# A change to a kernel

A Trainium2 kernel in Tile for eight cores. Each change is traced through the code before it is run; then its result is given, and at the end why.

## The inputs

From the reference program:

~~~python
D_MODEL = 1024
BATCH = 1
SEQ = 512
DEPTH = 1
D_PLE = 256
EPS = 1e-6
GLA_HEADS = 4
GLA_DK = 64
GLA_DV = 128
GLA_LOWRANK = 16
GLA_TAU = 16.0
GLA_CHUNK = 64
GLA_QK = GLA_HEADS * GLA_DK
GLA_V = GLA_HEADS * GLA_DV
CONV_WIDTH = D_MODEL // 2
CONV_K = 3
D_MIX = GLA_V + CONV_WIDTH
IN_SPLIT_SIZES = (GLA_QK, GLA_QK, GLA_V, GLA_V, GLA_LOWRANK, CONV_WIDTH, CONV_WIDTH, CONV_WIDTH)
D_IN = sum(IN_SPLIT_SIZES)
IN_SPLIT_POINTS = tuple(int(c) for c in np.cumsum(IN_SPLIT_SIZES)[:-1])
N_GROUPS = 4
EXPERTS_PER_GROUP = 4
N_EXPERTS = N_GROUPS * EXPERTS_PER_GROUP
TOP_K = 2
D_EXPERT = D_MODEL // 2
kernel_name = "hymba_gla_shortconv_hiermoe_ple"
_drawn_inputs = setup_float32
def setup_float32(seed: int = 0) -> dict:
    key = jax.random.key(0)
    ks = jax.random.split(key, 24)
    f32 = jnp.float32
    def nrm(k, shape, scale):
        return jax.random.normal(k, shape, f32) * scale
    def gain(k, shape):
        return 1.0 + 0.02 * jax.random.normal(k, shape, f32)
    L = DEPTH
    return {
        "x": nrm(ks[0], (BATCH, SEQ, D_MODEL), 1.0),
        "p": nrm(ks[1], (DEPTH, BATCH, SEQ, D_PLE), 1.0),
        "g_mix": gain(ks[2], (L, D_MODEL)),
        "w_in": nrm(ks[3], (L, D_MODEL, D_IN), D_MODEL ** -0.5),
        "w_gla_gate": nrm(ks[4], (L, GLA_LOWRANK, GLA_QK), GLA_LOWRANK ** -0.5),
        "b_gla_gate": nrm(ks[5], (L, GLA_QK), 0.1),
        "g_gla_out": gain(ks[6], (L, GLA_DV)),
        "w_conv": nrm(ks[7], (L, CONV_K, CONV_WIDTH), CONV_K ** -0.5),
        "w_out": nrm(ks[8], (L, D_MIX, D_MODEL), D_MIX ** -0.5),
        "g_moe": gain(ks[9], (L, D_MODEL)),
        "w_group": nrm(ks[10], (L, D_MODEL, N_GROUPS), D_MODEL ** -0.5),
        "b_group": nrm(ks[11], (L, N_GROUPS), 0.01),
        "w_router": nrm(ks[12], (L, D_MODEL, N_EXPERTS), D_MODEL ** -0.5),
        "b_router": nrm(ks[13], (L, N_EXPERTS), 0.01),
        "w_exp_gate": nrm(ks[14], (L, N_EXPERTS, D_MODEL, D_EXPERT), D_MODEL ** -0.5),
        "w_exp_up": nrm(ks[15], (L, N_EXPERTS, D_MODEL, D_EXPERT), D_MODEL ** -0.5),
        "w_exp_down": nrm(ks[16], (L, N_EXPERTS, D_EXPERT, D_MODEL), D_EXPERT ** -0.5),
        "g_ple": gain(ks[17], (L, D_MODEL)),
        "w_ple_gate": nrm(ks[18], (L, D_MODEL, D_MODEL), D_MODEL ** -0.5),
        "w_ple_proj": nrm(ks[19], (L, D_PLE, D_MODEL), D_PLE ** -0.5),
        "g_final": gain(ks[20], (D_MODEL,)),
    }
def setup_float32(seed=0):
    import zlib
    import numpy as np
    out = dict(_drawn_inputs(seed))
    spreads = {}
    factors = {'b_gla_gate': 2.73,
     'g_gla_out': 5.081,
     'g_moe': 3.58,
     'b_group': 4.377,
     'b_router': 8.0,
     'g_ple': 8.0,
     'g_final': 2.952}
    for name, (base, spread) in spreads.items():
        noise = np.random.default_rng([zlib.crc32(name.encode()), seed]).standard_normal(out[name].shape)
        drawn = base * np.exp(spread * noise) if base else spread * noise
        out[name] = __import__('jax').numpy.asarray(drawn.astype(out[name].dtype))
    for name, factor in factors.items():
        out[name] = (out[name] * factor).astype(out[name].dtype)
    return out
def setup_inputs():
    return {k: jnp.asarray(v).astype(jnp.bfloat16) for k, v in setup_float32(0).items()}
~~~

## The kernel

This version passes the check below. Parts that the changes do not touch are left out, as marked.

~~~python
import math
from concourse import bass, mybir
F32 = mybir.dt.float32
BF16 = mybir.dt.bfloat16
I32 = mybir.dt.int32
ALU = mybir.AluOpType
ACT = mybir.ActivationFunctionType
AX = mybir.AxisListType
GROUPS = [list(range(8))]
EPS = 1e-6
CAP = 128
def input_shard_spec():
    eight = ("core_a", "core_b", "hbm")
    return {
        "w_exp_gate": (None, eight, None, None),
        "w_exp_up": (None, eight, None, None),
        "w_exp_down": (None, eight, None, None),
    }
def kernel(tc, ins, outs):
    nc = tc.nc
    V, S, G, T, SP = nc.vector, nc.scalar, nc.gpsimd, nc.tensor, nc.sync
    out = outs[0][0]
    with tc.sbuf_pool(name="sb", bufs=1) as sb, tc.sbuf_pool(name="wk", bufs=2) as wk, \
            tc.psum_pool(name="pt", bufs=2) as pt, tc.psum_pool(name="pm", bufs=4) as pm, \
            tc.psum_pool(name="ps", bufs=1) as psm, tc.psum_pool(name="pw", bufs=1) as pw:
        shared = {"hall": "t8a", "allf": "t8a", "wcub": "t8b", "ob": "t8b", "ovf": "wout", "hh": "t4a", "xg": "t4a",
                  "hl": "t4b", "yy": "t4b"}
        def tile(shape, dt, name):
            return sb.tile(shape, dt, name=name, tag=shared.get(name, name))
        def mmt(dt=F32, cols=512):
            return pm.tile([128, cols], dt, name="mm", tag="mm")
        def mst(dt=F32, cols=512):
            return psm.tile([128, cols], dt, name="ms", tag="ms")
        def after(ins_, before, why="order"):
            tc.add_manual_dep(ins_.ins, before.ins.name, NOSYNC, reason=why)
        def trt(dt=BF16, cols=1024):
            return pt.tile([128, cols], dt, name="tr", tag="tr")
        NOSYNC = mybir.DependencyInfo(mybir.DependencyClass.NoSync, mybir.DependencyReason.DATA)
        wa = tile([128, 8, 32], BF16, "wa")
        V.memset(wa[:], 0.0)
        ones = tile([128, 128], BF16, "ones")
        V.memset(ones[:], 1.0)
        hot = tile([128, 512], BF16, "hot")
        V.memset(hot[:], 0.0)
        scrap = pw.tile([128, 512], F32, name="scrap")
        def warm(n, after=None):
            for _ in range(n):
                w = T.matmul(scrap[:], lhsT=ones[:], rhs=hot[:], start=True, stop=True)
                if after is not None:
                    tc.add_manual_dep(w.ins, after.ins.name, NOSYNC, reason="in the wait behind this one")
            return w
        with tc.high_priority():
            spid = SP.partition_id()
            vpid = V.partition_id()
        S.preload_act_table_set("natural_log_exp_and_others")
        w0 = warm(6)
        x_dram = ins["x"][0]
        w_in = ins["w_in"][0].rearrange("(k p) f -> p k f", p=128)
        rows = tile([24, 128], BF16, "rows")
        rows2 = tile([5, 128], BF16, "rows2")
        S.dma_start(out=rows[0:8, :], in_=ins["g_mix"][0].rearrange("(k p) -> k p", p=128))
        S.dma_start(out=wa[:, :, 0:16], in_=w_in[:, :, 1536:1552])
        S.dma_start(out=rows[8:16, :], in_=ins["g_moe"][0].rearrange("(k p) -> k p", p=128))
        S.dma_start(out=rows[16:24, :], in_=ins["g_ple"][0].rearrange("(k p) -> k p", p=128))
        head_s = SP.snap(spid // 2, min_val=0, max_val=3)
        half_s = SP.snap(spid % 2, min_val=0, max_val=1)
        xt = tile([128, 2, 1024], BF16, "xt")
        for m in range(2):
            SP.dma_start(out=xt[:, m], in_=x_dram[bass.ds(half_s * 256 + m * 128, 128), :])
        wkq = tile([128, 8, 128], BF16, "wkq")
        wvg = tile([128, 8, 256], BF16, "wvg")
        wcub = tile([128, 3, 8, 128], BF16, "wcub")
        wgate = tile([16, 64], BF16, "wgate")
        xh = tile([16, 128], BF16, "xh")
        SP.dma_start(out=wkq[:, :, 0:64], in_=w_in[:, :, bass.ds(256 + head_s * 64, 64)])
        SP.dma_start(out=wkq[:, :, 64:128], in_=w_in[:, :, bass.ds(head_s * 64, 64)])
        SP.dma_start(out=wcub[:, 0], in_=w_in[:, :, bass.ds(2064 + head_s * 128, 128)])
        SP.dma_start(out=xh[:], in_=x_dram[bass.ds(half_s * 254, 2), :].rearrange("t (k p) -> (t k) p", p=128))
        SP.dma_start(out=wcub[:, 1], in_=w_in[:, :, bass.ds(2576 + head_s * 128, 128)])
        SP.dma_start(out=wgate[:], in_=ins["w_gla_gate"][0][:, bass.ds(head_s * 64, 64)])
        SP.dma_start(out=rows2[0:3, :], in_=ins["w_conv"][0][:, bass.ds(head_s * 128, 128)])
        SP.dma_start(out=rows2[3:4, :].rearrange("a (d f) -> a d f", d=2),
                     in_=ins["b_gla_gate"][0:1, bass.ds(head_s * 64, 64)].unsqueeze(1).broadcast_to([1, 2, 64]))
        SP.dma_start(out=rows2[4:5, :], in_=ins["g_gla_out"][0:1, :])
        SP.dma_start(out=wcub[:, 2], in_=w_in[:, :, bass.ds(1552 + head_s * 128, 128)])
        SP.dma_start(out=wvg[:, :, 0:128], in_=w_in[:, :, bass.ds(512 + head_s * 128, 128)])
        SP.dma_start(out=wvg[:, :, 128:256], in_=w_in[:, :, bass.ds(1024 + head_s * 128, 128)])
        xown = tile([128, 512], BF16, "xown")
        pown = tile([64, 256], BF16, "pown")
        wrt = tile([128, 8, 20], BF16, "wrt")
        brt = tile([64, 20], BF16, "brt")
        gated = {}
        def load(event, dst, src):
            gated.setdefault(event, []).append(SP.dma_start(out=dst, in_=src))
        def fire(event, ins_):
            for d in gated.pop(event, ()):
                tc.add_manual_dep(d.ins, ins_.ins.name,
                                  mybir.DependencyInfo(mybir.DependencyClass.Sync, mybir.DependencyReason.DATA),
                                  reason="keep the DMA queues free for the exchange")
        wout = tile([128, 8, 1024], BF16, "wout")
        wo_src = ins["w_out"][0].rearrange("(k p) f -> p k f", p=128)
        gfin = tile([128, 512], BF16, "gfin")
        wpp = tile([128, 2, 1024], BF16, "wpp")
        wg = tile([128, 2, 8, 512], BF16, "wg")
        wu = tile([128, 2, 8, 512], BF16, "wu")
        wd = tile([128, 2, 4, 1024], BF16, "wd")
        wpg = tile([128, 8, 1024], BF16, "wpg")
        wg_src = [ins["w_exp_gate"][0, e].rearrange("(k p) f -> p k f", p=128) for e in range(2)]
        wu_src = [ins["w_exp_up"][0, e].rearrange("(k p) f -> p k f", p=128) for e in range(2)]
        wd_src = [ins["w_exp_down"][0, e].rearrange("(k p) f -> p k f", p=128) for e in range(2)]
        for c in (2, 3, 0, 1):
            SP.dma_start(out=wout[:, 2 * c:2 * c + 2], in_=wo_src[:, 2 * c:2 * c + 2])
        for b in range(2):
            src = bass.ds(b * 256 + spid * 32, 32)
# ... lines 115 to 121 left out
        SP.dma_start(out=wrt[:, :, 4:20], in_=ins["w_router"][0].rearrange("(k p) f -> p k f", p=128))
        load("state", wg[:, 0, 0:4], wg_src[0][:, 0:4])
        load("state", wg[:, 0, 4:8], wg_src[0][:, 4:8])
        load("y", wu[:, 0, 0:4], wu_src[0][:, 0:4])
        load("y", wu[:, 0, 4:8], wu_src[0][:, 4:8])
        load("y", wg[:, 1, 0:4], wg_src[1][:, 0:4])
        load("y", wg[:, 1, 4:8], wg_src[1][:, 4:8])
        load("comb", wu[:, 1], wu_src[1])
        load("comb", wd[:, 0], wd_src[0])
        load("comb", wd[:, 1], wd_src[1])
        load("comb", wpp[:], ins["w_ple_proj"][0].rearrange("(k p) f -> p k f", p=128))
        load("comb", wpg[:], ins["w_ple_gate"][0].rearrange("(k p) f -> p k f", p=128))
        for h in range(2):
            load("comb", gfin[h * 64:(h + 1) * 64, :],
                 ins["g_final"][h * 512:(h + 1) * 512].unsqueeze(0).broadcast_to([64, 512]))
        half_v = V.snap(vpid % 2, min_val=0, max_val=1)
        peer_v = V.snap((vpid // 2) * 2, min_val=0, max_val=6)
        idb = tile([128, 128], BF16, "idb")
        G.affine_select(out=idb[:], in_=ones[:], pattern=[[-1, 128]], compare_op=ALU.is_equal,
                        fill=0.0, base=0, channel_multiplier=1)
        idf = tile([128, 128], F32, "idf")
        V.tensor_copy(idf[:], idb[:])
        mhalf = tile([128, 2], F32, "mhalf")
        G.memset(mhalf[:], -0.5)
        onesq = tile([128, 128], F32, "onesq")
        G.memset(onesq[:], 1.0)
        spread = tile([16, 4, 32], BF16, "spread")
        G.tensor_copy(spread[:], idb[0:16, 0:32].unsqueeze(1).broadcast_to([16, 4, 32]))
        causal = tile([128, 128], BF16, "causal")
        G.affine_select(out=causal[:], in_=ones[:], pattern=[[1, 128]], compare_op=ALU.is_ge,
                        fill=0.0, base=0, channel_multiplier=-1)
        sgn = tile([128, 1], F32, "sgn")
        G.memset(sgn[0:64, :], -1.0 / 16)
        G.memset(sgn[64:128, :], 1.0 / 16)
        halfm = tile([128, 2], F32, "halfm")
        G.memset(halfm[:, 0:1], 0.0)
        G.memset(halfm[:, 1:2], 1.0)
        hm = tile([128, 1], F32, "hm")
        V.tensor_copy(hm[:], halfm[:, bass.ds(half_v, 1)])
        strict = tile([128, 128], BF16, "strict")
        G.affine_select(out=strict[:], in_=ones[:], pattern=[[1, 128]], compare_op=ALU.is_gt,
                        fill=0.0, base=0, channel_multiplier=-1)
        iota = tile([128, 128], BF16, "iota")
        G.iota(iota[:], pattern=[[1, 128]], base=0, channel_multiplier=0,
               allow_small_or_imprecise_dtypes=True)
        eps_o = tile([128, 1], F32, "eps_o")
        G.memset(eps_o[:], 128 * EPS)
        eps_d = tile([128, 1], F32, "eps_d")
        G.memset(eps_d[:], EPS)
        def rsqrt(dst, src, eps):
            V.tensor_scalar(dst, src, eps, None, ALU.add)
            G.tensor_tensor(dst, dst, mhalf[:, 0:dst.shape[1]], ALU.pow)
        def rsqrt_act(dst, src, eps, scale=1.0):
            S.activation(dst, src, ACT.Ln, bias=eps[:], scale=scale)
            return S.activation(dst, dst, ACT.Exp, scale=-0.5)
        cps = mst(BF16, 1024)
        one = T.transpose(cps[:, 0:24], rows[:], idb[0:24, 0:24])
        after(one, w0)
        w0 = warm(2, one)
        cols = tile([128, 29], F32, "cols")
        V.tensor_copy(cols[:, 0:24], cps[:, 0:24])
        gmix, gmoe, gple = cols[:, 0:8], cols[:, 8:16], cols[:, 16:24]
        wcv, bz = cols[:, 24:27], cols[:, 27:28]
        gout = tile([128, 1], F32, "gout")
        rt = tile([128, 2], F32, "rt")
        sq0 = wk.tile([128, 1024], BF16, name="sq")
        S.activation(sq0[:], xt[:, 0], ACT.Square, accum_out=rt[:, 0:1])
        sq1 = wk.tile([128, 1024], BF16, name="sq")
        V.scalar_tensor_tensor(sq1[:], xt[:, 1], 1.0, xt[:, 1], ALU.mult, ALU.mult, accum_out=rt[:, 1:2])
        hh = tile([128, 8, 258], BF16, "hh")
        hl = tile([128, 8, 258], BF16, "hl")
        tpv = [trt()[:].rearrange("p (k t) -> p k t", k=4) for q in range(2)]
        order = [q * 4 + k for k in range(4) for q in range(2)]
        for m in range(2):
            for kk in order:
                one = T.transpose(tpv[kk // 4][:, kk % 4, m * 128:(m + 1) * 128],
                                  xt[:, m, kk * 128:(kk + 1) * 128], idb[:])
                if m == 0 and kk < 2:
                    after(one, w0)
        for kk in order:
            S.activation(hh[:, kk, 2:258], tpv[kk // 4][:, kk % 4], ACT.Copy, scale=gmix[:, kk:kk + 1])
            lo = V.scalar_tensor_tensor(hl[:, kk, 2:258], tpv[kk // 4][:, kk % 4], gmix[:, kk:kk + 1], hh[:, kk, 2:258],
                                   ALU.mult, ALU.subtract)
            if kk == order[2]:
                mid_lo = lo
        hx = (hh, hl)
        tph = mst(BF16, 1024)
        T.transpose(tph[:, 0:16], xh[:], idb[0:16, 0:16])
        xhf = tile([128, 2, 8], F32, "xhf")
        one = V.tensor_copy(xhf[:], tph[:, 0:16].rearrange("p (t k) -> p t k", t=2))
        xhq = tile([128, 2, 8], F32, "xhq")
        G.tensor_tensor(xhq[:], xhf[:], xhf[:], ALU.mult)
        G.tensor_tensor(xhf[:], xhf[:], gmix.unsqueeze(1).broadcast_to([128, 2, 8]), ALU.mult)
        G.tensor_copy(hh[:, :, 0:2].rearrange("p k t -> p t k"), xhf[:])
        G.tensor_tensor(hl[:, :, 0:2].rearrange("p k t -> p t k"), xhf[:],
                        hh[:, :, 0:2].rearrange("p k t -> p t k"), ALU.subtract)
        after(V.tensor_scalar(rt[:], rt[:], 1024 * EPS, None, ALU.add), mid_lo)
        G.tensor_tensor(rt[:], rt[:], mhalf[:], ALU.pow)
        V.tensor_scalar(rt[:], rt[:], 32.0, None, ALU.mult)
        dg = tile([128, 2, 128], F32, "dg")
        prb = mst()
        for m in range(2):
            V.tensor_scalar(dg[:, m], idf[:], rt[:, m:m + 1], None, ALU.mult)
            T.matmul(prb[:, m * 128:(m + 1) * 128], lhsT=onesq[:], rhs=dg[:, m], start=True, stop=True)
        rB = tile([128, 258], F32, "rB")
        S.copy(rB[:, 2:258], prb[:, 0:256])
        pwg = mst()
        T.matmul(pwg[:, 0:128], lhsT=spread[:].rearrange("a c k -> a (c k)"),
                 rhs=wgate[:].unsqueeze(1).broadcast_to([16, 2, 64]), start=True, stop=True)
        wgf = tile([128, 128], F32, "wgf")
        V.tensor_copy(wgf[:], pwg[:, 0:128])
        tpr = mst(BF16, 1024)
        T.transpose(tpr[:, 0:5], rows2[:], idb[0:5, 0:5])
        V.tensor_copy(cols[:, 24:29], tpr[:, 0:5])
        V.tensor_scalar(gout[:], cols[:, 28:29], math.sqrt(128.0), None, ALU.mult)
        pa, pkq = mmt(), mmt()
        pc = [mmt(), mmt()]
        def step(t, i, kk, parts):
            first, last = t == 0 and i == 0, t == 1 and i == 7
            if "a" in parts:
                g = kk // 2
                T.matmul(pa[g * 32:(g + 1) * 32, 0:256], lhsT=wa[:, kk], rhs=hx[t][:, kk, 2:258],
                         start=(t == 0 and kk % 2 == 0), stop=(t == 1 and kk % 2 == 1), tile_position=(0, g * 32))
            if "k" in parts:
                T.matmul(pkq[:, 0:256], lhsT=wkq[:, kk], rhs=hx[t][:, kk, 2:258], start=first, stop=last)
            for n, part in enumerate("cu"):
                if part in parts:
                    T.matmul(pc[n][:, 0:258], lhsT=wcub[:, n, kk], rhs=hx[t][:, kk, 0:258], start=first, stop=last)
        for i in range(4):
            step(0, i, order[i], "k")
        for i in range(4, 8):
            step(0, i, order[i], "k")
            for c in (2 * i - 8, 2 * i - 7):
                step(0, c, order[c], "c")
        for i, kk in enumerate(order):
            step(0, i, kk, "u")
        for t in range(2):
            for i, kk in enumerate(order):
                step(t, i, kk, "a")
        for i, kk in enumerate(order):
            step(1, i, kk, "k")
        aT = tile([128, 256], F32, "aT")
        V.tensor_tensor(aT[:], pa[:, 0:256], rB[:, 2:258], ALU.mult)
        pz = trt(F32, 512)
        T.matmul(pz[:, 0:256], lhsT=wgf[:], rhs=aT[:], start=True, stop=True)
        for i, kk in enumerate(order):
            step(1, i, kk, "cu")
        prh = mst()
        T.matmul(prh[:, 0:16], lhsT=onesq[:], rhs=xhq[:].rearrange("p t k -> p (t k)"), start=True, stop=True)
        rh2 = tile([128, 2], F32, "rh2")
        V.tensor_reduce(out=rh2[:], in_=prh[:, 0:16].rearrange("p (t k) -> p t k", t=2), axis=AX.X, op=ALU.add)
        rsqrt(rh2[:], rh2[:], 1024 * EPS)
        V.tensor_scalar(rB[:, 0:2], rh2[:], 32.0, hm[:], ALU.mult, ALU.mult)
        kq = tile([128, 4, 64], F32, "kq")
        V.tensor_tensor(kq[:].rearrange("p n t -> p (n t)"), pkq[:, 0:256], rB[:, 2:258], ALU.mult)
        pb = mmt()
        n = 0
        for t in range(2):
            for k in range(8):
                T.matmul(pb[:, 0:256], lhsT=wcub[:, 2, k], rhs=hx[t][:, k, 2:258], start=(n == 0), stop=(n == 15))
                n += 1
        pc.append(pb)
# ... lines 284 to 325 left out
        with tc.collective(replica_groups=GROUPS, shared_outs=[every[:], ryc[:], ryg[:]], sems=3) as cc:
# ... lines 327 to 341 left out
            inc = cc.remote_dma_broadcast_einops(
                ryc[:], yc[:].rearrange("p c (s i) -> p c s i", i=32), remote_sem=cc.sems[1],
                rearrange="R p c S i -> S p R c i")
            cc.wait_inc(cc.sems[1], inc, acquire=[ryc[:]])
            vg = tile([128, 2, 256], F32, "vg")
            v, gg = vg[:, :, 0:128], vg[:, :, 128:256]
# ... lines 348 to 387 left out
            inc = cc.remote_dma_broadcast_einops(every[:], pay[:], remote_sem=cc.sems[0], repeat="R p f -> S p R f")
            cc.wait_inc(cc.sems[0], inc, acquire=[every[:]])
            po = [mmt() for m in range(2)]
            for m in range(2):
# ... lines 392 to 395 left out
            C2 = [slice(0, 256), slice(256, 512)]
            def outproj(ry, steps):
                rya = ry[:].rearrange("p (a b) c i -> p a b c i", b=2)
                for n in steps:
                    g, l, a = (1, 0)[n // 8], n // 4 % 2, n % 4
                    for h in range(2):
                        for b in range(2):
                            o = h * 64 + b * 32
                            for c in range(2):
                                T.matmul(px[c][o:o + 32, 0:256], lhsT=rya[:, a, b, l, :], tile_position=(0, o),
                                         rhs=wout[:, g * 4 + a, h * 512 + c * 256:h * 512 + (c + 1) * 256],
                                         start=(n == 0), stop=(n == 15))
# ... lines 408 to 441 left out
            inc = cc.remote_dma_broadcast_einops(
                ryg[:], yg[:].rearrange("p c (s i) -> p c s i", i=32), remote_sem=cc.sems[2],
                rearrange="R p c S i -> S p R c i")
            cc.wait_inc(cc.sems[2], inc, acquire=[ryg[:]])
        pair = tile([128, 128], F32, "pair")
        one = G.tensor_tensor(pair[:, 0:64], idf[:, 0:64], idf[:, 64:128], ALU.add)
        G.tensor_copy(pair[:, 64:128], pair[:, 0:64])
        fold = tile([128, 4, 64], BF16, "fold")
        G.memset(fold[:], 0.0)
        fold16 = tile([128, 16], F32, "fold16")
        one = V.tensor_reduce(out=fold16[:], in_=idf[:].rearrange("p (r i) -> p i r", i=16), axis=AX.X, op=ALU.add)
# ... lines 453 to 456 left out
        x1 = tile([128, 512], F32, "x1")
# ... lines 458 to 461 left out
        for c in range(2):
            V.tensor_tensor(x1[:, C2[c]], px[c][:, 0:256], xown[:, C2[c]], ALU.add)
            sq = wk.tile([128, 1024], BF16, name="sq")
# ... lines 465 to 475 left out
        S.activation(hs[:, C2[0]], x1[:, C2[0]], ACT.Copy, scale=r1[:])
        V.tensor_scalar(hs[:, C2[1]], x1[:, C2[1]], r1[:], None, ALU.mult)
        hall = tile([128, 4, 1024], BF16, "hall")
        def route():
            plg = mmt()
            for h in range(2):
                for c in range(4):
                    last = T.matmul(plg[0:64, 0:20], lhsT=x1T[:, c, h * 64:(h + 1) * 64], rhs=wrf[:, h * 4 + c],
                             start=(h == 0 and c == 0), stop=(h == 1 and c == 3))
            warm(8, last)
            lg = tile([64, 20], F32, "lg")
            V.scalar_tensor_tensor(lg[:], plg[0:64, 0:20], r1[0:64, :], brt[:], ALU.mult, ALU.add)
            gm = tile([64, 1], F32, "gm")
            V.tensor_reduce(out=gm[:], in_=lg[:, 0:4], axis=AX.X, op=ALU.max)
            pen = tile([64, 4], F32, "pen")
            V.tensor_scalar(pen[:], lg[:, 0:4], gm[:], -1e30, ALU.is_lt, ALU.mult)
            ml = tile([64, 16], F32, "ml")
            V.tensor_tensor(ml[:].rearrange("p (g e) -> p g e", e=4), lg[:, 4:20].rearrange("p (g e) -> p g e", e=4),
                            pen[:].unsqueeze(2).broadcast_to([64, 4, 4]), ALU.add)
            top = tile([64, 8], F32, "top")
            V.max(top[:], ml[:])
            gd = tile([64, 20], F32, "gd")
            V.tensor_scalar(gd[:, 0:4], lg[:, 0:4], gm[:], None, ALU.subtract)
            V.tensor_scalar(gd[:, 4:20], ml[:], top[:, 0:1], None, ALU.subtract)
            ge = tile([64, 20], F32, "ge")
            last_exp = S.activation(ge[:], gd[:], ACT.Exp)
            gsum = tile([64, 2], F32, "gsum")
            V.tensor_reduce(out=gsum[:, 0:1], in_=ge[:, 0:4], axis=AX.X, op=ALU.add)
            comb = tile([64, 16], F32, "comb")
            V.scalar_tensor_tensor(comb[:], ml[:], top[:, 1:2], ge[:, 4:20], ALU.is_ge, ALU.mult, accum_out=gsum[:, 1:2])
            den = tile([64, 1], F32, "den")
            V.tensor_tensor(den[:], gsum[:, 0:1], gsum[:, 1:2], ALU.mult)
            V.reciprocal(den[:], den[:])
            fire("comb", V.tensor_scalar(comb[:], comb[:], den[:], None, ALU.mult))
            pre = S.preload_act_table_set("silu_and_others")
            tc.add_manual_dep(pre.ins, last_exp.ins.name,
                              mybir.DependencyInfo(mybir.DependencyClass.NoSync, mybir.DependencyReason.DATA),
                              reason="after the last exponential of the routing")
            return comb
        cmb = tile([128, 4, 2], F32, "cmb")
        with tc.collective(replica_groups=GROUPS, shared_outs=[hall[:], cmb[:]], sems=2) as cc:
            rh, rc = cc.sems
            inc = 0
            for h in range(2):
                inc += cc.remote_dma_broadcast_einops(
                    hall[:, :, h * 512:(h + 1) * 512], hs[h * 64:(h + 1) * 64, :], remote_sem=rh,
                    repeat="R (j i) d -> S (R i) j d", sizes={"j": 4, "i": 16})
            comb = route()
            incc = cc.remote_dma_broadcast_einops(
                cmb[:], comb[:], remote_sem=rc,
                rearrange="R (j i) (S e) -> S (R i) j e", sizes={"j": 4, "i": 16, "e": 2})
            cc.wait_inc(rc, incc, acquire=[cmb[:]])
            cc.wait_inc(rh, inc, acquire=[hall[:]])
        selz = tile([128, 14], BF16, "selz")
        G.memset(selz[:, 0:6], 0.0)
        sel = selz[:, 6:14]
        cmbf = cmb[:].rearrange("p j e -> p (j e)")
        V.tensor_scalar(sel, cmbf, 0.0, None, ALU.is_gt)
        ppos = mmt()
        T.matmul(ppos[:, 0:8], lhsT=strict[:], rhs=sel, start=True, stop=False)
        for j in range(1, 4):
            T.matmul(ppos[:, 0:8], lhsT=ones[:], rhs=selz[:, 6 - 2 * j:14 - 2 * j], start=False, stop=(j == 3))
        pcnt = mmt()
        for j in range(4):
            T.matmul(pcnt[:, 0:2], lhsT=ones[:], rhs=sel[:, 2 * j:2 * j + 2], start=(j == 0), stop=(j == 3))
        off = tile([128, 8], F32, "off")
        V.tensor_scalar(off[:], cmbf, 0.0, 4096.0, ALU.is_le, ALU.mult)
        pos = tile([128, 8], F32, "pos")
        V.tensor_tensor(pos[:], ppos[:, 0:8], off[:], ALU.add)
        cnt = tile([1, 1], I32, "cnt")
        V.tensor_reduce(out=cnt[:], in_=pcnt[0:1, 0:2], axis=AX.X, op=ALU.max)
        ob = tile([128, 4, 1024], BF16, "ob")
        def experts(r, PT, yy):
            po_ = pos
            if r:
                po_ = tile([128, 8], F32, f"pos{r}")
                V.tensor_scalar(po_[:], pos[:], float(-CAP * r), None, ALU.add)
            P = tile([128, 4, 2, 128], BF16, "P")
            Pw = tile([128, 4, 2, 128], BF16, "Pw")
            for j in range(4):
                for e in range(2):
                    V.tensor_scalar(P[:, j, e], iota[:], po_[:, 2 * j + e:2 * j + e + 1], None, ALU.is_equal)
            for j in range(4):
                for e in range(2):
                    G.tensor_scalar(Pw[:, j, e], iota[:], po_[:, 2 * j + e:2 * j + e + 1],
                                    cmb[:, j, e:e + 1], ALU.is_equal, ALU.mult)
            xg = tile([128, 8, 2, 128], BF16, "xg")
            for k in range(8):
                q = mmt()
                for j in range(4):
                    T.matmul(q[:, 0:256], lhsT=hall[:, j, k * 128:(k + 1) * 128],
                             rhs=P[:, j].rearrange("p e s -> p (e s)"), start=(j == 0), stop=(j == 3))
                d = xg[:, k].rearrange("p e s -> p (e s)")
                if k % 2 == 0:
                    S.activation(d, q[:, 0:256], ACT.Copy, scale=gmoe[:, k:k + 1])
                else:
                    V.tensor_scalar(d, q[:, 0:256], gmoe[:, k:k + 1], None, ALU.mult)
            hid = tile([128, 2, 4, 128], BF16, "hid")
            for e in range(2):
                for f in range(4):
                    fs = slice(f * 128, (f + 1) * 128)
                    qg = mmt()
                    qu = mmt()
                    for k in range(8):
                        T.matmul(qg[:, 0:128], lhsT=wg[:, e, k, fs], rhs=xg[:, k, e], start=(k == 0), stop=(k == 7))
                    for k in range(8):
                        T.matmul(qu[:, 0:128], lhsT=wu[:, e, k, fs], rhs=xg[:, k, e], start=(k == 0), stop=(k == 7))
                    sg = wk.tile([128, 128], F32, name="sg")
                    S.activation(sg[:], qg[:, 0:128], ACT.Silu)
                    V.tensor_tensor(hid[:, e, f], sg[:], qu[:, 0:128], ALU.mult)
            for e in range(2):
                tq = trt()
                for j in range(4):
                    T.transpose(tq[:, j * 128:(j + 1) * 128], Pw[:, j, e], idb[:])
                V.tensor_copy(PT[e], tq[:, 0:512])
            for e in range(2):
                for h in range(2):
                    q = mmt()
                    for f in range(4):
                        T.matmul(q[:], lhsT=hid[:, e, f], rhs=wd[:, e, f, h * 512:(h + 1) * 512],
                                 start=(f == 0), stop=(f == 3))
                    if h == 0:
                        S.copy(yy[e][:, 0:512], q[:])
                    else:
                        last = V.tensor_copy(yy[e][:, 512:1024], q[:])
            return last
        def scatter(j, PT, yy, on_pool):
            for h in range(2):
                q = mmt()
                for e in range(2):
                    T.matmul(q[:], lhsT=PT[e][:, j * 128:(j + 1) * 128], rhs=yy[e][:, h * 512:(h + 1) * 512],
                             start=(e == 0), stop=(e == 1))
                d = ob[:, j, h * 512:(h + 1) * 512]
                if h == 0 and on_pool:
                    part = wk.tile([128, 512], BF16, name="part")
                    S.copy(part[:], q[:])
                    G.tensor_tensor(d, part[:], d, ALU.add)
                else:
                    last = V.tensor_tensor(d, q[:], d, ALU.add)
            return last
        def fold_gain(kk, behind, on_act=False):
            if on_act:
                one = S.activation(wpg[:, kk], wpg[:, kk], ACT.Copy, scale=gple[:, kk:kk + 1])
            else:
                one = V.tensor_scalar(wpg[:, kk], wpg[:, kk], gple[:, kk:kk + 1], None, ALU.mult)
                after(one, behind)
        yy0 = tile([128, 2, 1024], BF16, "yy")
        PT0 = tile([128, 2, 512], BF16, "PT")
        G.memset(ob[:], 0.0)
        last = experts(0, [PT0[:, e] for e in range(2)], [yy0[:, e] for e in range(2)])
        nmax = nc.values_load(cnt[0:1, 0:1], min_val=0, max_val=512)
        with tc.If(nmax > CAP):
            ovf = tile([128, 8, 1024], BF16, "ovf")
            for r in range(1, 4):
                PTr, yyr = [ovf[:, 2 + e, 0:512] for e in range(2)], [ovf[:, e] for e in range(2)]
                experts(r, PTr, yyr)
                for j in range(4):
                    scatter(j, PTr, yyr, False)
        rj = [tile([128, 1024], BF16, f"rj{j}") for j in range(4)]
        with tc.collective(replica_groups=GROUPS, shared_outs=[t[:] for t in rj], sems=4) as cc:
            incs = []
            for j in range(4):
                last = scatter(j, [PT0[:, e] for e in range(2)], [yy0[:, e] for e in range(2)], j < 3)
                incs.append(cc.remote_dma_broadcast_einops(
                    rj[j][:], ob[:, j], remote_sem=cc.sems[j], rearrange="R (S i) f -> S (R i) f", sizes={"i": 16}))
            for j in range(4):
                cc.wait_inc(cc.sems[j], incs[j], acquire=[rj[j][:]])
        for kk in range(8):
            fold_gain(kk, last, kk > 5)
        ppp = mmt()
        for k in range(2):
            for h in range(2):
                T.matmul(ppp[h * 64:(h + 1) * 64, :], lhsT=pT[:, k], rhs=wpp[:, k, h * 512:(h + 1) * 512],
                         start=(k == 0), stop=(k == 1))
        pph = tile([128, 512], F32, "pph")
        S.activation(pph[:], ppp[:], ACT.Copy, scale=0.5)
        px2 = [mmt(), mmt()]
        for c in range(2):
            for h in range(2):
                T.matmul(px2[c][h * 64:(h + 1) * 64, 0:256], lhsT=idf[:, h * 64:(h + 1) * 64], rhs=x1[:, C2[c]],
                         start=True, stop=False)
        for j in range(4):
            for c in range(2):
                for h in range(2):
                    T.matmul(px2[c][h * 64:(h + 1) * 64, 0:256], lhsT=fold[:, j],
                             rhs=rj[j][:, h * 512 + c * 256:h * 512 + (c + 1) * 256], start=False, stop=(j == 3))
        x2b = tile([128, 512], BF16, "x2b")
        S.copy(x2b[:, C2[0]], px2[0][:, 0:256])
        V.tensor_copy(x2b[:, C2[1]], px2[1][:, 0:256])
        x2T = tile([128, 4, 128], BF16, "x2T")
        for c in range(2):
            t2 = trt()
            for i in range(2):
                T.transpose(t2[:, i * 128:(i + 1) * 128], x2b[:, c * 256 + i * 128:c * 256 + (i + 1) * 128], idb[:])
            if c == 0:
                S.copy(x2T[:, 0:2], t2[:, 0:256].rearrange("p (c n) -> p c n", c=2))
            else:
                V.tensor_copy(x2T[:, 2:4], t2[:, 0:256].rearrange("p (c n) -> p c n", c=2))
        ss2 = tile([128, 2], F32, "ss2")
        for c in range(2):
            sq = wk.tile([128, 1024], BF16, name="sq")
            S.activation(sq[:, 0:256], px2[c][:, 0:256], ACT.Square, accum_out=ss2[:, c:c + 1])
        pr2 = trt(F32, 512)
        for c in range(2):
            T.matmul(pr2[:, 0:1], lhsT=pair[:], rhs=ss2[:, c:c + 1], start=(c == 0), stop=(c == 1))
        r2s = tile([128, 1], F32, "r2s")
        V.tensor_scalar(r2s[:], pr2[:, 0:1], 1024 * EPS, 1.0 / 256, ALU.add, ALU.mult)
        G.tensor_tensor(r2s[:], r2s[:], mhalf[:, 0:1], ALU.pow)
        th = tile([128, 512], F32, "th")
# ... lines 685 to 687 left out
        for c in range(2):
            pgt = mmt()
            for kk in range(8):
                for h in range(2):
                    T.matmul(pgt[h * 64:(h + 1) * 64, 0:256], lhsT=x2T[:, kk % 4, (kk // 4) * 64:(kk // 4) * 64 + 64],
                             rhs=wpg[:, kk, h * 512 + c * 256:h * 512 + (c + 1) * 256], start=(kk == 0), stop=(kk == 7))
            last_tanh = S.activation(th[:, C2[c]], pgt[:, 0:256], ACT.Tanh, scale=r2s[:])
            V.scalar_tensor_tensor(th[:, C2[c]], th[:, C2[c]], 1.0, pph[:, C2[c]], ALU.add, ALU.mult)
            V.tensor_tensor(x3[:, C2[c]], th[:, C2[c]], px2[c][:, 0:256], ALU.add)
            sq = wk.tile([128, 1024], BF16, name="sq")
            V.scalar_tensor_tensor(sq[:, 0:256], x3[:, C2[c]], 1.0, x3[:, C2[c]], ALU.mult, ALU.mult,
                                   accum_out=ss3[:, c:c + 1])
            (G if c == 0 else V).tensor_tensor(x3g[:, C2[c]], x3[:, C2[c]], gfin[:, C2[c]], ALU.mult)
        pre = S.preload_act_table_set("natural_log_exp_and_others")
        tc.add_manual_dep(pre.ins, last_tanh.ins.name, NOSYNC, reason="after the last tanh")
# ... lines 703 to 707 left out
        fin = tile([128, 512], BF16, "fin")
        S.activation(fin[:, C2[0]], x3g[:, C2[0]], ACT.Copy, scale=r3[:])
        V.tensor_scalar(fin[:, C2[1]], x3g[:, C2[1]], r3[:], None, ALU.mult)
        allf = tile([128, 8, 512], BF16, "allf")
        with tc.collective(replica_groups=GROUPS, shared_outs=[allf[:]], sems=1) as cc:
            (recv,) = cc.sems
            inc = cc.remote_dma_broadcast_einops(allf[:], fin[:], remote_sem=recv, repeat="R p f -> S p R f")
            cc.wait_inc(recv, inc, acquire=[allf[:]])
        for h in range(2):
            for b in range(2):
# ... lines 718 to 721 left out
~~~

## The check

Each version is built for the chip and then run in the instruction-level simulator with its race detector on. The run must end, and the outputs must be finite and agree with the reference within bounds. A version can fail by a data race, a semaphore race, a deadlock, NaN or inf, wrong values, a read of memory that it has not written, or a refusal by the build. The simulator fills memory that was never written with NaN and refuses most reads of bytes that still belong to an earlier tile. Tile gives a tile its slot at its first write; tiles of one tag take their slots in the order in which the code first writes them, while other ready work may be reordered; a deadlock over slots is found when the kernel is built. The race detector takes semaphore waits and drains, with what follows from them, as order. Queue order serves between TensorE's matmuls and transposes, except in the row-tile case below; on another engine it does not order a compute instruction's write after an earlier compute instruction's read, whatever the distance. It also counts as data races, when nothing orders them, two engines on one PSUM bank and 32-partition quadrant, reads included; two matmuls from different row tiles of one tiling mode into one bank and quadrant; and two Pool instructions in which different Q7 cores both read or both write the same 16 partitions, the cores being counted from each operand's start partition. A wait on an engine's compute instruction covers its earlier compute instructions. Most reads of SBUF or PSUM bytes last written under another tensor's name are refused, padding included.

## Change 1, to the kernel above

~~~diff
--- before.py
+++ after.py
@@ -23,7 +23,7 @@
     with tc.sbuf_pool(name="sb", bufs=1) as sb, tc.sbuf_pool(name="wk", bufs=2) as wk, \
             tc.psum_pool(name="pt", bufs=2) as pt, tc.psum_pool(name="pm", bufs=4) as pm, \
             tc.psum_pool(name="ps", bufs=1) as psm, tc.psum_pool(name="pw", bufs=1) as pw:
-        shared = {"hall": "t8a", "allf": "t8a", "wcub": "t8b", "ob": "t8b", "ovf": "wout", "hh": "t4a", "xg": "t4a",
+        shared = {"hall": "t8a", "allf": "t8a", "wcub": "t8b", "ob": "t8b", "ovf": "wout", "ovy": "t4b", "ovr": "xt", "hh": "t4a", "xg": "t4a",
                   "hl": "t4b", "yy": "t4b"}
         def tile(shape, dt, name):
             return sb.tile(shape, dt, name=name, tag=shared.get(name, name))
@@ -59,9 +59,9 @@
         rows = tile([24, 128], BF16, "rows")
         rows2 = tile([5, 128], BF16, "rows2")
         S.dma_start(out=rows[0:8, :], in_=ins["g_mix"][0].rearrange("(k p) -> k p", p=128))
-        S.dma_start(out=wa[:, :, 0:16], in_=w_in[:, :, 1536:1552])
         S.dma_start(out=rows[8:16, :], in_=ins["g_moe"][0].rearrange("(k p) -> k p", p=128))
         S.dma_start(out=rows[16:24, :], in_=ins["g_ple"][0].rearrange("(k p) -> k p", p=128))
+        S.dma_start(out=wa[:, :, 0:16], in_=w_in[:, :, 1536:1552])
         head_s = SP.snap(spid // 2, min_val=0, max_val=3)
         half_s = SP.snap(spid % 2, min_val=0, max_val=1)
         xt = tile([128, 2, 1024], BF16, "xt")
@@ -140,7 +140,7 @@
         G.affine_select(out=idb[:], in_=ones[:], pattern=[[-1, 128]], compare_op=ALU.is_equal,
                         fill=0.0, base=0, channel_multiplier=1)
         idf = tile([128, 128], F32, "idf")
-        V.tensor_copy(idf[:], idb[:])
+        got_idf = V.tensor_copy(idf[:], idb[:])
         mhalf = tile([128, 2], F32, "mhalf")
         G.memset(mhalf[:], -0.5)
         onesq = tile([128, 128], F32, "onesq")
@@ -179,7 +179,7 @@
         after(one, w0)
         w0 = warm(2, one)
         cols = tile([128, 29], F32, "cols")
-        V.tensor_copy(cols[:, 0:24], cps[:, 0:24])
+        got_cols = V.tensor_copy(cols[:, 0:24], cps[:, 0:24])
         gmix, gmoe, gple = cols[:, 0:8], cols[:, 8:16], cols[:, 16:24]
         wcv, bz = cols[:, 24:27], cols[:, 27:28]
         gout = tile([128, 1], F32, "gout")
@@ -187,7 +187,9 @@
         sq0 = wk.tile([128, 1024], BF16, name="sq")
         S.activation(sq0[:], xt[:, 0], ACT.Square, accum_out=rt[:, 0:1])
         sq1 = wk.tile([128, 1024], BF16, name="sq")
-        V.scalar_tensor_tensor(sq1[:], xt[:, 1], 1.0, xt[:, 1], ALU.mult, ALU.mult, accum_out=rt[:, 1:2])
+        one = V.scalar_tensor_tensor(sq1[:], xt[:, 1], 1.0, xt[:, 1], ALU.mult, ALU.mult, accum_out=rt[:, 1:2])
+        after(one, got_cols)
+        after(one, got_idf)
         hh = tile([128, 8, 258], BF16, "hh")
         hl = tile([128, 8, 258], BF16, "hl")
         tpv = [trt()[:].rearrange("p (k t) -> p k t", k=4) for q in range(2)]
@@ -209,6 +211,7 @@
         T.transpose(tph[:, 0:16], xh[:], idb[0:16, 0:16])
         xhf = tile([128, 2, 8], F32, "xhf")
         one = V.tensor_copy(xhf[:], tph[:, 0:16].rearrange("p (t k) -> p t k", t=2))
+        after(one, mid_lo)
         xhq = tile([128, 2, 8], F32, "xhq")
         G.tensor_tensor(xhq[:], xhf[:], xhf[:], ALU.mult)
         G.tensor_tensor(xhf[:], xhf[:], gmix.unsqueeze(1).broadcast_to([128, 2, 8]), ALU.mult)
@@ -542,8 +545,8 @@
         V.tensor_scalar(off[:], cmbf, 0.0, 4096.0, ALU.is_le, ALU.mult)
         pos = tile([128, 8], F32, "pos")
         V.tensor_tensor(pos[:], ppos[:, 0:8], off[:], ALU.add)
-        cnt = tile([1, 1], I32, "cnt")
-        V.tensor_reduce(out=cnt[:], in_=pcnt[0:1, 0:2], axis=AX.X, op=ALU.max)
+        most = tile([16, 1], F32, "most")
+        V.tensor_reduce(out=most[:], in_=pcnt[0:16, 0:2], axis=AX.X, op=ALU.max)
         ob = tile([128, 4, 1024], BF16, "ob")
         def experts(r, PT, yy):
             po_ = pos
@@ -599,49 +602,67 @@
                     else:
                         last = V.tensor_copy(yy[e][:, 512:1024], q[:])
             return last
-        def scatter(j, PT, yy, on_pool):
+        def scatter(j, PT, yy, dst, add=False):
             for h in range(2):
                 q = mmt()
                 for e in range(2):
                     T.matmul(q[:], lhsT=PT[e][:, j * 128:(j + 1) * 128], rhs=yy[e][:, h * 512:(h + 1) * 512],
                              start=(e == 0), stop=(e == 1))
-                d = ob[:, j, h * 512:(h + 1) * 512]
-                if h == 0 and on_pool:
-                    part = wk.tile([128, 512], BF16, name="part")
-                    S.copy(part[:], q[:])
-                    G.tensor_tensor(d, part[:], d, ALU.add)
+                d = dst[:, h * 512:(h + 1) * 512]
+                if add:
+                    V.tensor_tensor(d, q[:], d, ALU.add)
+                elif h == 0:
+                    S.copy(d, q[:])
                 else:
-                    last = V.tensor_tensor(d, q[:], d, ALU.add)
-            return last
-        def fold_gain(kk, behind, on_act=False):
-            if on_act:
-                one = S.activation(wpg[:, kk], wpg[:, kk], ACT.Copy, scale=gple[:, kk:kk + 1])
-            else:
-                one = V.tensor_scalar(wpg[:, kk], wpg[:, kk], gple[:, kk:kk + 1], None, ALU.mult)
-                after(one, behind)
+                    last = V.tensor_copy(d, q[:])
+            return last if not add else None
+        def fold_gain(kk, behind):
+            one = V.tensor_scalar(wpg[:, kk], wpg[:, kk], gple[:, kk:kk + 1], None, ALU.mult)
+            after(one, behind)
         yy0 = tile([128, 2, 1024], BF16, "yy")
         PT0 = tile([128, 2, 512], BF16, "PT")
-        G.memset(ob[:], 0.0)
-        last = experts(0, [PT0[:, e] for e in range(2)], [yy0[:, e] for e in range(2)])
-        nmax = nc.values_load(cnt[0:1, 0:1], min_val=0, max_val=512)
-        with tc.If(nmax > CAP):
-            ovf = tile([128, 8, 1024], BF16, "ovf")
-            for r in range(1, 4):
-                PTr, yyr = [ovf[:, 2 + e, 0:512] for e in range(2)], [ovf[:, e] for e in range(2)]
-                experts(r, PTr, yyr)
-                for j in range(4):
-                    scatter(j, PTr, yyr, False)
+        experts(0, [PT0[:, e] for e in range(2)], [yy0[:, e] for e in range(2)])
         rj = [tile([128, 1024], BF16, f"rj{j}") for j in range(4)]
-        with tc.collective(replica_groups=GROUPS, shared_outs=[t[:] for t in rj], sems=4) as cc:
+        counts = tile([16, 8, 1], F32, "counts")
+        with tc.collective(replica_groups=GROUPS, shared_outs=[counts[:]] + [t[:] for t in rj], sems=5) as cc:
+            inc = cc.remote_dma_broadcast_einops(counts[:], most[:], remote_sem=cc.sems[4], repeat="R p f -> S p R f")
+            cc.wait_inc(cc.sems[4], inc, acquire=[counts[:]])
+            cnt = tile([1, 1], I32, "cnt")
+            V.tensor_reduce(out=cnt[:], in_=counts[0:1].rearrange("p r f -> p (r f)"), axis=AX.X, op=ALU.max)
             incs = []
             for j in range(4):
-                last = scatter(j, [PT0[:, e] for e in range(2)], [yy0[:, e] for e in range(2)], j < 3)
+                last = scatter(j, [PT0[:, e] for e in range(2)], [yy0[:, e] for e in range(2)], ob[:, j])
                 incs.append(cc.remote_dma_broadcast_einops(
                     rj[j][:], ob[:, j], remote_sem=cc.sems[j], rearrange="R (S i) f -> S (R i) f", sizes={"i": 16}))
             for j in range(4):
                 cc.wait_inc(cc.sems[j], incs[j], acquire=[rj[j][:]])
+        nmax = nc.values_load(cnt[0:1, 0:1], min_val=0, max_val=512)
+        with tc.If(nmax > CAP):
+            ovf = tile([128, 8, 1024], BF16, "ovf")
+            ovy = tile([128, 2, 1024], BF16, "ovy")
+            ovr = tile([128, 2, 1024], BF16, "ovr")
+            rjx = [ovf[:, 5], ovf[:, 6], ovf[:, 7], ovr[:, 0]]
+            for r in range(1, 4):
+                PTr, yyr = [ovf[:, 0, e * 512:(e + 1) * 512] for e in range(2)], [ovy[:, e] for e in range(2)]
+                experts(r, PTr, yyr)
+                for j in range(4):
+                    scatter(j, PTr, yyr, ovf[:, 1 + j], r > 1)
+            with tc.collective(replica_groups=GROUPS, shared_outs=rjx, sems=4) as cc:
+                incs = []
+                for j in range(4):
+                    incs.append(cc.remote_dma_broadcast_einops(
+                        rjx[j], ovf[:, 1 + j], remote_sem=cc.sems[j],
+                        rearrange="R (S i) f -> S (R i) f", sizes={"i": 16}))
+                for j in range(4):
+                    cc.wait_inc(cc.sems[j], incs[j], acquire=[rjx[j]])
+            pxr = mmt()
+            for j in range(4):
+                for h in range(2):
+                    T.matmul(pxr[h * 64:(h + 1) * 64, :], lhsT=fold[:, j], rhs=rjx[j][:, h * 512:(h + 1) * 512],
+                             start=(j == 0), stop=(j == 3))
+            V.tensor_tensor(x1[:], x1[:], pxr[:], ALU.add)
         for kk in range(8):
-            fold_gain(kk, last, kk > 5)
+            fold_gain(kk, last)
         ppp = mmt()
         for k in range(2):
             for h in range(2):
~~~

### Trace

1. Hunks in order.
 a. `shared` maps `ovy` to tag `t4b` (with `hl`, `yy`) and `ovr` to `xt`'s tag.
 b. The `wa` load moves behind the three `rows` loads on the S queue.
 c. `got_idf` and `got_cols` name existing V copies, and the `sq1` square gets edges behind both.
 d. The `xhf` copy gets an edge behind `mid_lo`.
 e. `cnt` gives way to `most` [16,1] F32, reduced from `pcnt[0:16, 0:2]`.
 f. `scatter` takes `dst` and `add`; the Pool add, `part`, the `ob` memset and the S form of `fold_gain` go.
 g. The fourth collective gets `counts` [16,8,1] and a fifth semaphore. `cnt` is reduced from `counts`.
 h. The `If` moves behind that collective, and gains `ovy`, `ovr`, a collective with 4 semaphores, `pxr`, and an add into `x1`.

2. The DMA order. `wa` is written by `V.memset(wa[:], 0.0)` and then by the load into columns 0:16. Program order of that pair is kept, so it is the same write-after-write dependency, which Tile tracks. `rows[0:24]` still has all three loads ahead of `T.transpose(cps[:, 0:24], rows[:], ...)`. Closed.

3. Do the new edges close a cycle? The `cols` copy needs `cps`, which needs `rows`, `idb` and `w0`. The `idf` copy needs `idb`. Neither needs `rt` or `sq1`. `mid_lo` is the `hl` write at `order[2]`; it needs `tpv`, `hh` and `gmix`, not `xhf`.

4. The `ms` tag has one bank, in the order `cps`, `tph`, `prb`, `pwg`, `tpr`, `prh`. `tph` is held until the `xhf` copy, now behind `mid_lo`. `mid_lo` reads `tpv` in the `pt` pool, not an `ms` bank. `prb` comes after `tph` and needs `rt`, whose add is also behind `mid_lo`. The edges all point one way: `cols`, then `hh` and `hl`, then `xhf`, then `prb`. Both `sq` slots are free for `sq0` and `sq1`. No cycle.

5. `most`: V reads `pcnt[0:16, 0:2]`, fully written by the four matmuls with `ones` as stationary operand, so every partition holds the same counts. One PSUM input and an SBUF fp32 output are legal. `most` [16,1] goes by `repeat="R p f -> S p R f"` to `counts` [16,8,1], the form of `fin` [128,512] to `allf` [128,8,512]. Eight sources fill eight columns on 16 partitions, with no unwritten entry.

6. `cnt`: `counts[0:1].rearrange("p r f -> p (r f)")` is [1,8], reduced to [1,1] I32 by max. The read follows `cc.wait_inc(cc.sems[4], inc, acquire=[counts[:]])`. Every core takes the max of the same eight numbers, so all eight take the same branch.

7. Could waiting for `counts` inside the collective lock? The count sends need only `most` and the peers' readiness on `counts` and `rj0..rj3`. The four `rj` tiles have tags of their own. No core's `most` depends on another's `counts` within this collective. Semaphores 0 to 3 serve one `rj` each and semaphore 4 the counts, so no two transfers share one. An earlier collective likewise waits midway and sends afterwards. No cycle.

8. `scatter` without add, j = 0: h = 0, `S.copy(ob[:,0,0:512], q)`; h = 1, V copies `ob[:,0,512:1024]`. Each `q` is its own bank of four, read by one engine, after the matmul. j = 2 and j = 3 are alike, so all 4×1024 columns of `ob` are written before `ob[:, j]` is sent, and the lost zero fill is not missed. The wait that went with the memset (slot `t8b` after `wcub`) passes to the first copy, `ob`'s new first write. `last` is set at h = 1, and the add calls return None unused.

9. Slots in the `If`. `ovy` follows `yy0` in `t4b`; `yy0`'s last reads are the scatters of j = 0..3, now before the `If`. Its size is 2×1024 bf16, like `yy`. `ovr` is `xt`'s size; `xt`'s printed reads are all in the opening. `ovf` takes `wout`'s slot, read last by `outproj`. `xg`, `P`, `Pw` and `hid` are rewritten after round 0 has read them. `hall` is still live, since `allf` comes only at the end. Does any tile wait for a later one? None found.

10. The branch by hand. r = 1: `PTr` is in `ovf[:,0]`, 2×512 columns; `yyr` is `ovy[:,0..1]`; the scatters write `ovf[:,1..4]` with add false. r = 2 and r = 3 add onto them, with one PSUM input and one SBUF input. Remote outputs are `ovf[:,5..7]` and `ovr[:,0]`, disjoint from rows 0..4; `ovr[:,1]` is neither written nor read. Ready and acquire name these slices.

11. `pxr`: h = 0 writes partitions 0:64 and h = 1 writes 64:128, each with K = 128, 512 columns, one bank, starting at j = 0. The quadrants are disjoint, so the second start clears nothing of the first, as the Trainium skill's PSUM page states: groups in different quadrants of one bank are independent. V then adds `pxr` into `x1`, and `px2` reads `x1` later. Remainder values reach `px2` through `x1` instead of `ob`, the same sum but for rounding.

12. Does a collective inside `tc.If` build, and does skipping it leave the later `allf` collective waiting on an uneven count? The Trainium skill does not say. The branch is uniform. With 512 tokens, two picks and 16 experts, the mean load is 64 against `CAP` = 128, so the branch is probably skipped; the biases could skew this. No printed line shows a failure here.

13. `fold_gain`: all eight run on V in place on `wpg`, behind `last`, which is now before the `If`. The edge points backwards in program order and on the same engine. The matmuls reading `wpg` come after by data dependency. `fold`, `x1` and `gple` are defined earlier; filling of `fold` beyond its memset lies in left-out lines.

14. Space: `part` leaves two slots of 1 KiB, `most` and `counts` add a few dozen bytes, and the shared names add nothing. Growth is negative.

15. Weighing: no race, unwritten read or cycle was found. The riskiest new access is the peers' write into `ovf[:,5..7]` and `ovr[:,0]` inside the branch, closed by the ready signal that names these slices, by `cc.wait_inc(cc.sems[j], incs[j], acquire=[rjx[j]])` for this core's later reads, and by the shared count. The open risk is the build or a hang over a conditional collective. The forecast is a pass.

Verdict before the run: it passes the check (chance of passing: 66 in 100).

### Result

The version passed the check.

## Why change 1 passed

A near version deadlocked:

~~~text
concourse.bass_interp.DeadlockException: Deadlock detected!
Tile rjx_2054 (needed by I-2055, InstRemoteDMABroadcastHostgenTriggerAnt from kernel.py::648) is waiting for a slot of tag 'wg' of pool 'sb' (bufs=1); all of that tag's slots are held by wg_163.
If the tiles on a line above must be live at the same time, raise bufs= for their tag or give some of them another tag.
Core 0, ins I-2057, InstRemoteDMABroadcastHostgenTriggerAnt from kernel.py::651 deadlocked waiting for instruction I-2055, InstRemoteDMABroadcastHostgenTriggerAnt from kernel.py::648 to complete in instruction I-2057
[cut]
~~~

From that version to this one:

~~~diff
--- before.py
+++ after.py
@@ -24,5 +24,5 @@
             tc.psum_pool(name="pt", bufs=2) as pt, tc.psum_pool(name="pm", bufs=4) as pm, \
             tc.psum_pool(name="ps", bufs=1) as psm, tc.psum_pool(name="pw", bufs=1) as pw:
-        shared = {"hall": "t8a", "allf": "t8a", "wcub": "t8b", "ob": "t8b", "ovf": "wout", "rjx": "wg", "hh": "t4a", "xg": "t4a",
+        shared = {"hall": "t8a", "allf": "t8a", "wcub": "t8b", "ob": "t8b", "ovf": "wout", "ovy": "t4b", "ovr": "xt", "hh": "t4a", "xg": "t4a",
                   "hl": "t4b", "yy": "t4b"}
         def tile(shape, dt, name):
@@ -640,22 +640,24 @@
         with tc.If(nmax > CAP):
             ovf = tile([128, 8, 1024], BF16, "ovf")
+            ovy = tile([128, 2, 1024], BF16, "ovy")
+            ovr = tile([128, 2, 1024], BF16, "ovr")
+            rjx = [ovf[:, 5], ovf[:, 6], ovf[:, 7], ovr[:, 0]]
             for r in range(1, 4):
-                PTr, yyr = [ovf[:, 2 + e, 0:512] for e in range(2)], [ovf[:, e] for e in range(2)]
+                PTr, yyr = [ovf[:, 0, e * 512:(e + 1) * 512] for e in range(2)], [ovy[:, e] for e in range(2)]
                 experts(r, PTr, yyr)
                 for j in range(4):
-                    scatter(j, PTr, yyr, ovf[:, 4 + j], r > 1)
-            rjx = tile([128, 4, 1024], BF16, "rjx")
-            with tc.collective(replica_groups=GROUPS, shared_outs=[rjx[:]], sems=4) as cc:
+                    scatter(j, PTr, yyr, ovf[:, 1 + j], r > 1)
+            with tc.collective(replica_groups=GROUPS, shared_outs=rjx, sems=4) as cc:
                 incs = []
                 for j in range(4):
                     incs.append(cc.remote_dma_broadcast_einops(
-                        rjx[:, j], ovf[:, 4 + j], remote_sem=cc.sems[j],
+                        rjx[j], ovf[:, 1 + j], remote_sem=cc.sems[j],
                         rearrange="R (S i) f -> S (R i) f", sizes={"i": 16}))
                 for j in range(4):
-                    cc.wait_inc(cc.sems[j], incs[j], acquire=[rjx[:, j]])
+                    cc.wait_inc(cc.sems[j], incs[j], acquire=[rjx[j]])
             pxr = mmt()
             for j in range(4):
                 for h in range(2):
-                    T.matmul(pxr[h * 64:(h + 1) * 64, :], lhsT=fold[:, j], rhs=rjx[:, j, h * 512:(h + 1) * 512],
+                    T.matmul(pxr[h * 64:(h + 1) * 64, :], lhsT=fold[:, j], rhs=rjx[j][:, h * 512:(h + 1) * 512],
                              start=(j == 0), stop=(j == 3))
             V.tensor_tensor(x1[:], x1[:], pxr[:], ALU.add)
~~~

The weak point is where the overflow branch gets room for the peers' rows. In the near version `"rjx": "wg"` made the receive buffer wait for the weights' slot, and the message says "all of that tag's slots are held by wg_163". By the line numbers of the diff below it, the instruction that needs the slot (I-2055) comes from line 648, `with tc.collective(replica_groups=GROUPS, shared_outs=[rjx[:]], sems=4) as cc:`, and a send from line 651 (I-2057) waits for it.

`wg` is loaded before the `If`, and `experts(r, PTr, yyr)` reads it inside the arm for r = 1 to 3. Those reads precede `rjx` in the code, so order of use alone does not explain the wait. Likely a tile from outside that an arm reads is given up only once the arm, scheduled as one unit, is over; the message names the holder, not that reason.

The passing version gives the arm only slots whose printed last reads come before `tc.If(nmax > CAP)`: `ovf` takes `wout`'s (last printed use in `outproj`), `ovy` takes `yy0`'s (last used by the four scatters), and `ovr` takes `xt`'s (opening only). The receive rows are `rjx = [ovf[:, 5], ovf[:, 6], ovf[:, 7], ovr[:, 0]]`, which need no slot of `wg`; the three in `ovf` lie in the slot of `wout`, whose printed reads are over. Tile finds this deadlock while building, so the near version gives no program for a chip.

The trace in hindsight. Step 9 decided it: it placed the last reads of `yy0`, `wout` and `xt` before the branch, though it did not ask what happens to an outside tile read inside it.

Step 7 is loose in "likewise waits midway and sends afterwards": `cc.wait_inc` by default executes nothing and holds no engine; later uses of the `acquire=` buffers on this core wait for the count.

The pass settles step 12's doubt that a collective inside `tc.If` builds. Its "probably skipped" was a guess, and no result shown says whether the arm ran. Step 1g calls the `rj` collective the fourth, but it is the third of those printed. Step 8 is too wide in "all 4×1024 columns of `ob` are written before `ob[:, j]` is sent": each `ob[:, j]` is sent after its own scatter, which is all that the send needs. Step 13 left the rest of `fold` to left-out lines. Recounted: 512 × 2 / 16 = 64, and `part` held two slots of 1 KiB.

To carry over. When a buffer first written inside a Tile `If` shares a tag of `bufs=1` with a tile from outside, check that the outside tile's last uses come before the `If`; reads earlier in the same arm did not free `wg` here.
